# A change to a kernel

A Trainium2 kernel in raw Bass for eight cores. Each change is traced through the code before it is run; then its result is given, and at the end why.

## The inputs

From the reference program:

~~~python
D_MODEL = 2048
BATCH = 4
SEQ = 2048
DEPTH = 1
DEC_BATCH = 128
DEC_SEQ = 1
PAST_LEN = 16384
D_MIX = D_MODEL
D_GDN = D_MIX // 2
D_POOL = D_MIX - D_GDN
GDN_HEAD_DIM = 128
GDN_HEADS = D_GDN // GDN_HEAD_DIM
D_QKV = 3 * D_GDN
CONV_W = 4
CHUNK = 64
POOL_WINDOWS = (2, 4, 8, 16)
POOL_GROUPS = len(POOL_WINDOWS)
POOL_GROUP_DIM = D_POOL // POOL_GROUPS
POOL_BUF = max(POOL_WINDOWS) - 1
D_FF = 4 * D_MODEL
N_IN = D_QKV + D_GDN + 2 * GDN_HEADS + D_POOL
EPS = 1e-6
def setup_inputs(seed: int = 0) -> dict:
    key = jax.random.key(seed)
    ks = jax.random.split(key, 20)
    f32 = jnp.float32
    nrm = lambda k, shape, scale: jax.random.normal(k, shape, f32) * scale
    gain = lambda k, n: 1.0 + 0.05 * jax.random.normal(k, (DEPTH, n), f32)
    return {
        "x_prompt": nrm(ks[0], (BATCH, SEQ, D_MODEL), 1.0),
        "x_sample": nrm(ks[1], (DEC_BATCH, DEC_SEQ, D_MODEL), 1.0),
        "state_gdn": nrm(ks[2], (DEPTH, DEC_BATCH, GDN_HEADS, GDN_HEAD_DIM, GDN_HEAD_DIM), 0.1),
        "state_conv": nrm(ks[3], (DEPTH, DEC_BATCH, CONV_W - 1, D_QKV), 1.0),
        "state_pool": nrm(ks[4], (DEPTH, DEC_BATCH, POOL_BUF, D_POOL), 1.0),
        "norm_pre_mix": gain(ks[5], D_MODEL),
        "w_in": nrm(ks[6], (DEPTH, D_MODEL, N_IN), D_MODEL ** -0.5),
        "conv_w": nrm(ks[7], (DEPTH, CONV_W, D_QKV), CONV_W ** -0.5),
        "a_log": jnp.log(jax.random.uniform(ks[8], (DEPTH, GDN_HEADS), f32, 1.0, 16.0)),
        "dt_bias": nrm(ks[9], (DEPTH, GDN_HEADS), 0.1),
        "norm_gdn_out": gain(ks[10], GDN_HEAD_DIM),
        "w_pool": nrm(ks[11], (DEPTH, POOL_GROUPS, POOL_GROUP_DIM, POOL_GROUP_DIM), POOL_GROUP_DIM ** -0.5),
        "pool_scale": 1.0 + 0.1 * jax.random.normal(ks[12], (DEPTH, D_POOL), f32),
        "w_out": nrm(ks[13], (DEPTH, D_MIX, D_MODEL), D_MIX ** -0.5),
        "norm_post_mix": gain(ks[14], D_MODEL),
        "norm_pre_mlp": gain(ks[15], D_MODEL),
        "w_up": nrm(ks[16], (DEPTH, D_MODEL, D_FF), D_MODEL ** -0.5),
        "w_down": nrm(ks[17], (DEPTH, D_FF, D_MODEL), D_FF ** -0.5),
        "norm_post_mlp": gain(ks[18], D_MODEL),
    }
~~~

## The kernel

This version passes the check below. Parts that the changes do not touch are left out, as marked.

~~~python
from contextlib import ExitStack
import numpy as np
import concourse.bass as bass
import concourse.mybir as mybir
from concourse.bass_utils import run_bass_kernel_spmd
F32 = mybir.dt.float32
BF16 = mybir.dt.bfloat16
AF = mybir.ActivationFunctionType
ALU = mybir.AluOpType
D = 2048
NIN = 5136
TP = 1024
# ... lines 13 to 19 left out
UB = ((0, 347), (347, 347), (694, 346))
# ... lines 21 to 34 left out
KQVN = {"q": 0, "k": 1, "v": 2}
# ... lines 36 to 39 left out
DV_A = ["A"] + ["Z%d" % l for l in LEV] + ["kd"]
DV_B = ["A"] + ["Z%d" % l for l in LEV] + ["kd", "intra"]
# ... lines 42 to 67 left out
SV = ([x + str(h) + str(q) for h in H2 for x, q4 in (("x", 3), ("a", 5)) for q in range(q4)]
      + ["z%d%d%d" % (a, q, x) for a in H2 for q in H2 for x in H2]
      + ["m0", "m1", "sil", "sq", "nrm", "qs", "gd0", "gd1", "eb", "qk", "qkc", "kq0", "kq1", "ks", "dl0", "dl1", "dl2", "os0", "qk2", "os1", "osq",
         "rso", "os2", "os3", "mix", "dt0", "dt1"] + ["p%d%d" % (g, x) for g in range(4) for x in H2] + ["ke0", "ke1"])
SA = ["e0", "e1", "e2", "l0", "l1", "b0", "b1", "eg", "r0", "r1"] + ["pl%d" % k for k in range(8)]
SP = (["x%d%d" % (h, q) for h in H2 for q in range(3)] + ["z%d%d" % (a, q) for a in H2 for q in H2] + ["sq", "gd", "qk"]
      + ["S%d" % t for t in range(TS)] + ["os", "t0", "t1", "pl"])
sv_ = lambda name: SV.index(name) + 1
# ... lines 76 to 79 left out
class Plan:
    def __init__(self):
        self.items, self.units, self.banks = [], [], []
        self.last = {}
        self.rot = {}
        self.n = dict(cv=0, v=0, kk=0, raw=0, u=0, pp=0, tr=0)
        self.acc_user = {}
    def take(self, ph, sem, cnt):
        prev = self.last.get(ph)
        self.last[ph] = (sem, cnt)
        return prev
    def unit(self, kind, c0):
        self.units.append(dict(kind=kind, c0=c0, end=None))
        return len(self.units) - 1
    def wbank(self, u, low, high, sem, cnt, **kw):
        k = self.rot.get((low, high), 0)
        self.rot[(low, high)] = k + 1
        ph = low + k % (high - low)
        b = dict(idx=len(self.banks), unit=u, ph=ph, prev=self.take(ph, sem, cnt), **kw)
        self.banks.append(b)
        if u is not None:
            self.units[u]["end"] = b["idx"] + 1
        return b
    def proj(self, kind, h, part, bi, u, j):
        t0, n = BLK[bi]
        s = dict(kind=kind, h=h, part=part, bi=bi, t0=t0, n=n, unit=u, j=j, smp=16 if (part == 1 and bi == 2) else 0,
                 halo=0 if kind == "gate" else (16 if kind == "u" else 4), first=(h % 4 == 0 and bi == 0))
        c = self.n
        if kind in KQVN:
# ... lines 109 to 111 left out
            s["acc_free"] = self.acc_user.get(s["cv"] % 4)
# ... lines 113 to 119 left out
        elif kind == "gate":
# ... lines 121 to 127 left out
        if s["smp"] and kind != "gate":
            c["raw"] += 1
        s["bank"], s["done"] = len(self.banks), done
        self.banks.append(dict(idx=s["bank"], unit=u))
        self.units[u]["end"] = s["bank"] + 1
        return s
    def assign(self):
        k, odd = 0, 0
        for x in self.items:
            if x[0] == "nt":
                g = 2 * x[1] + x[2]
                if x[1] < 8:
                    x[3].append((3 + g % 4, ("x_hT", g - 3) if g >= 4 else None))
                else:
                    x[3].append((6, ("x_hT", g) if g > 16 else ("ab_dv", 6)))
            elif x[0] == "pq" and x[2] == 0:
# ... lines 144 to 150 left out
            elif x[0] == "pp":
                x[1]["prev"] = self.take(2, "pp_ac", x[1]["k"] + 1)
    def blocks(self, lst):
        out, todo = [], {}
        for b, spec in enumerate(lst + [None] * 5):
            if spec is not None:
                (kind, h, part, bi, u, j, new, done) = spec
                s = self.proj(kind, h, part, bi, u, j)
                s["new"] = new
                steps = {}
                if kind in KQVN:
                    steps = {"pc1": (1, 0), "pc2": (1, 1), "pc3": (1, 2), "ps0": (1, 3), "ps1": (2, 0), "ps2": (2, 1), "pm": (2, 2)}
                elif kind == "gate":
                    steps = {"ps0": (1, 0), "ps1": (1, 1), "ps2": (1, 2), "pm": (1, 2)}
                if kind == "k":
                    steps.update(pn0=(2, 3), pn1=(3, 1), pn2=(3, 2), pn3=(3, 3), pn4=(4, 0))
                for x, (db, q) in steps.items():
                    todo.setdefault((b + db, q), []).append((x, s))
            for qi in range(4):
                if spec is not None:
                    out.append(("pq", s, qi))
                out += todo.pop((b, qi), [])
            if spec is not None:
                if done:
                    out.append(("w", u))
                if kind == "u" and j == 1:
                    for dch in H2:
                        todo.setdefault((b + 1, 1 + 2 * dch), []).append(("pp", dict(g=h // 2, bi=bi, k=c2(self, "pp", 1), u=s["u"], dch=dch)))
                out.append(("slot", b))
        return out
    def units_of(self, kind, part, hs, c0, order="block"):
        us = [self.unit("w_in", c0 + h * 128) for h in hs[::2]]
        seq = [(ui, j, bi) for ui in range(len(us)) for j in H2 for bi in range(3)]
        if order == "block":
            seq = [(ui, j, bi) for bi in range(3) for ui in range(len(us)) for j in H2]
        if kind == "u":
            seq = [(ui, j, bi) for ui in range(len(us)) for bi in range(3) for j in H2]
        out = []
        for i, (ui, j, bi) in enumerate(seq):
            out.append((kind, hs[2 * ui + j], part, bi, us[ui], j, all(x[0] != ui for x in seq[:i]), all(x[0] != ui for x in seq[i + 1:])))
        return out
    def chunk(self, n):
        main = n >= 16
        lane = 3 + n % 2
        bank = lambda sem, cnt: (lane, self.take(lane, sem, cnt))
        gd, ga = "gd%d" % (n % 2), "ga%d" % (n % 2)
        n1 = [("gK", n) + bank(gd, V_(n, "A")), ("gI", n) + bank(ga, A_(n, "IL"))]
        n2 = []
        for l in LEV:
            (n1 if l < 3 else n2).append(("gW", n) + bank(ga, A_(n, "W%d" % l)) + (l,))
            (n1 if l < 3 else n2).append(("gZ", n) + bank(gd, V_(n, "Z%d" % l)) + (l,))
        n2 += [("gk", n), ("gD", n) + bank(gd, V_(n, "kd"))]
        if main:
            n2.append(("gQ", n) + bank(gd, V_(n, "intra")))
        if n + 2 < 32:
            n2.append(("gf", n + 2))
        return n1, n2
    def chain(self, n):
        main = n >= 16
        bank = lambda sem, cnt: (5, self.take(5, sem, cnt))
        c = [("gX", n) + bank("ca", CA_(n, "X")), ("gy", n) + bank("ca", CA_(n, "y")), ("gS", n) + bank("cd", CD_(n, "S"))]
        if main:
            c.append(("go", n, 6, self.take(6, "cd", CD_(n, "Fin"))))
        c.append(("gB", n))
        if main:
            c += [("gR", n) + bank("ca", CA_(n, "Ln")), ("gF", n)]
        return c
def c2(pl, k, n):
# ... lines 219 to 224 stand in the diff
    pos, acc = [0] * len(lists), [0.0] * len(lists)
    while any(pos[k] < len(l) for k, l in enumerate(lists)):
        k = min((k for k, l in enumerate(lists) if pos[k] < len(l)), key=lambda k: acc[k] / tot[k])
        x = lists[k][pos[k]]
        out.append(x)
# ... lines 230 to 247 stand in the diff
        out, b = [], 0
        for x in items:
            if lo <= b < hi:
                out.append(x)
            if x[0] == "slot":
                b += 1
        return out
    def pre(t, last):
        return ntile(t) + ([("x", t + 2), ("na", t + 2)] if t + 2 < last else [])
    second = {}
    W_Q, W_K, W_V, W_G, W_U = 0, 1024, 2048, 3072, 4112
    G0, G1 = [0, 1, 2, 3], [4, 5, 6, 7]
    it += [("x", 0), ("x", 1), ("na", 0), ("na", 1), ("w", None)]
    allb = pl.blocks(pl.units_of("k", 0, G0, W_K)
                     + pl.units_of("v", 0, G0, W_V) + pl.units_of("k", 0, G1, W_K) + pl.units_of("v", 0, G1, W_V)
                     + pl.units_of("k", 1, G0, W_K) + pl.units_of("v", 1, G0, W_V) + pl.units_of("q", 1, G0, W_Q)
                     + pl.units_of("gate", 1, G0, W_G) + pl.units_of("k", 1, G1, W_K) + pl.units_of("v", 1, G1, W_V) + pl.units_of("q", 1, G1, W_Q)
                     + pl.units_of("gate", 1, G1, W_G) + pl.units_of("u", 1, list(range(8)), W_U))
    for t in range(3):
        it += pre(t, 8)
    it += weave(slots(allb, 0, 4), pre(3, 8) + pre(4, 8) + pre(5, 8))
# ... lines 269 to 297 stand in the diff
    for ph in range(8):
        pl.last[ph] = None
    wo = [pl.unit("w_out", (x // 2, x % 2)) for x in range(3)]
    for p, n4 in [(p, n4) for n4 in range(4) for p in H2] + [(p, n4) for p in range(2, 9) for n4 in range(4)]:
        t = MID[p]
        b = pl.wbank(wo[min(2 * n4 + 1, 2)] if n4 < 2 else None, 2, 8, "o_ev", len(out) + 1)
        if n4 == 0:
            pl.units[wo[0]]["end"] = b["idx"] + 1
        out.append(dict(bank=b["idx"], n4=n4, t=t, p=p, i=len(out)))
        if t == 8 and n4 == 3:
            for q in range(4):
                comb.append(dict(bank=pl.wbank(None, 2, 8, "z_cb", len(comb) + 1)["idx"], q=q))
    def comb4(low):
        for q in range(4):
            comb.append(dict(bank=pl.wbank(None, low, 8, "z_cb", len(comb) + 1)["idx"], q=q))
    for G in range(8):
        us = [pl.unit("w_up", G * 1024 + k * 256) for k in range(4)]
        order = [(k, c0, n, j) for k in range(4) for j in H2 for c0, n in UB]
        if G == 0:
            order = [(k, c0, n, j) for c0, n in UB for k in H2 for j in H2] + order[12:]
        seen = set()
        for k, c0, n, j in order:
            b = pl.wbank(us[k], 2 if G == 0 and k < 2 and c0 < 694 else 0, 8, "f_re", len(up) + 1)
            up.append(dict(bank=b["idx"], i=len(up), unit=us[k], G=G, fc=k * 2 + j, j=j, c0=c0, n=n, new=k not in seen))
            seen.add(k)
        if G < 7:
            for n4 in range(4):
                w = pl.unit("w_down", (G, n4))
                for i in range(9):
                    b = pl.wbank(w, 0, 8, "f_dn", len(down) + 1)
                    down.append(dict(bank=b["idx"], i=len(down), unit=w, G=G, n4=n4, t=i, new=(i == 0)))
        else:
            for i in (8, 0, 1, 2, 3, 4, 5, 6, 7):
                for n4 in (2, 3, 0, 1):
                    b = pl.wbank(None, 0, 8, "f_dn", len(down) + 1)
                    down.append(dict(bank=b["idx"], i=len(down), unit=None, G=G, n4=n4, t=i, new=False))
                if i == 0:
                    comb4(0)
    return pl, out, up, down, comb
def build_program():
# ... lines 338 to 365 left out
    NV, NK, NCV, NPP, NUB = PL.n["v"], PL.n["kk"], PL.n["cv"], PL.n["pp"], PL.n["u"]
    with ExitStack() as st:
        sb = lambda n, s, d: st.enter_context(nc.sbuf_tensor(n, s, d))
        SEM = {}
        def sem(n):
            SEM[n] = st.enter_context(nc.semaphore(n))
            return SEM[n]
        pb = [st.enter_context(nc.psum_tensor("pb%d" % i, [128, 512], F32)) for i in range(8)]
# ... lines 374 to 420 left out
        for lane in H2:
            Ep.append(a1f(512))
            o = off[0]
            Em.append(a1f(512))
            IL.append(arena1b[:, 2 * o:2 * o + 512])
            Wb.append(arena1b[:, 2 * o + 512:2 * o + 1024])
            for lst in (Eb, DTB, DTBs, At, kg, qg, kd, intra):
                lst.append(a1b(512))
        Xb, yb, osq, qsq = (a1b(512) for _ in range(4))
        rsw, rg = a1f(512), a1f(512)
        acc = [a1f(400) for _ in range(4)]
# ... lines 432 to 434 left out
        assert off[0] <= 25152, off[0]
        uraw, uA, uB = [acc[0], acc[1]], rs, rk
        uw = [[acc[2 + k].bitcast(BF16)[:, x * 400:(x + 1) * 400] for x in H2] for k in H2]
# ... lines 438 to 457 left out
        assert o <= 6144, o
# ... lines 459 to 471 left out
        nrm = arena1[:, 18688:20736]
# ... lines 473 to 490 left out
        gp, ga, gd, gq, ge, fa, fo, gk = ([sem(x + "0"), sem(x + "1")] for x in ("gp", "ga", "gd", "gq", "ge", "fa", "fo", "gk"))
        cp, ca, cd, co, wp_d = sem("cp"), sem("ca"), sem("cd"), sem("co"), sem("wp_d")
        t_pe, t_dv, t_tl, t_out = sem("t_pe"), sem("t_dv"), sem("t_tl"), sem("t_out")
        s_p, s_v, s_a, dl_d = sem("s_p"), sem("s_v"), sem("s_a"), sem("dl_d")
# ... lines 495 to 512 left out
        V_END = sv_("ke1")
# ... lines 514 to 519 left out
        W_OUT0 = [i for i, u in enumerate(UNITS) if u["kind"] == "w_out"][0]
        def wo_tile(x):
            return wbuf[(W_OUT0 + x) % NW] if x < 3 else wox[x - 3]
        def w_tile(s):
            if s["unit"] is not None:
# ... lines 525 to 528 left out
        for it in ITEMS:
            if it[0] == "pq" and it[2] == 3:
                s = it[1]
                key = (s["kind"], s["part"], s["h"] // 4, s["bi"])
                if s["kind"] == "k":
                    DONE[key] = s["kk"] + 1
                elif "v" in s:
                    DONE[key] = s["v"] + 1
                else:
                    ud += 2 + s["h"] // 2 + (2 if s["bi"] == 0 else 0)
# ... lines 539 to 544 left out
        block = st.enter_context(nc.Block())
        @block.tensor
        def _(e):
            def free(prev):
                if prev is not None:
                    e.wait_ge(SEM[prev[0]], prev[1])
            def quarter(s, qi):
# ... lines 552 to 557 left out
                c0 = HC + s["t0"] - s["halo"]
                n = s["n"] + s["halo"] + s["smp"]
# ... lines 560 to 635 left out
            for it in ITEMS:
                k = it[0]
                if k == "pq":
                    quarter(it[1], it[2])
                elif k == "nt":
                    ntile(it[1], it[2], it[3][0])
                elif k == "pn1":
# ... lines 643 to 647 left out
                elif k == "ab1":
# ... lines 649 to 660 left out
                elif k == "ab2":
                    part = it[1]
                    e.wait_ge(ab_ac, 12 if part else 4)
                    e.wait_ge(ab_dv, 11 if part else 2)
                    e.matmul(out=pb[6][:, 0:64], lhsT=utri[:], rhs=gw[:], start=True, stop=True)
                    e.matmul(out=pb[6][:, 64:128], lhsT=onesf[:], rhs=gw[:], start=True, stop=True).then_inc(ab_mm, 1)
                elif k == "ab3":
                    part = it[1]
                    e.wait_ge(ab_dv, 14 if part else 5)
                    e.wait_ge(ab_ac, 14 if part else 6)
                    e.transpose(out=pb[6][0:64, 0:128], in_=gcs[:], identity=identf[:]).then_inc(ab_mm, 1)
                elif k == "pp":
                    s = it[1]
                    t0, n = BLK[s["bi"]]
                    e.wait_ge(u_dv, U_END[s["u"]])
                    e.wait_ge(u_dv, U_END[s["u"] - 1])
                    if s["k"] == 0:
                        e.wait_ge(wp_d, 16)
                    free(s["prev"])
                    for x in H2:
                        ins = e.matmul(out=pb[2][:, 0:n], lhsT=wpl[:, s["g"], x, s["dch"] * 128:(s["dch"] + 1) * 128],
                                       rhs=uw[(s["u"] // 2) % 2][x][:, 0:n], start=(x == 0), stop=(x == 1))
                    ins.then_inc(pp_mm, 1)
                elif k == "sx":
                    h, q = it[1], it[2]
                    e.wait_ge(st_d[h], 16)
                    e.wait_ge(ab_dv, 6)
                    i6 = 3 * h + q
                    if i6 >= 2:
                        e.wait_ge(s_v, sv_("x%d%d" % ((i6 - 2) // 3, (i6 - 2) % 3)))
                    for x in range(4):
                        ins = e.transpose(out=pb[6][:, (i6 % 2) * 256 + x * 48:(i6 % 2) * 256 + (x + 1) * 48], in_=stc[h][:, (q * 4 + x) * 128:(q * 4 + x + 1) * 128],
                                          identity=identf[0:48, 0:48])
                    ins.then_inc(s_p, 1)
                elif k == "sz":
                    a, q = it[1], it[2]
                    e.wait_ge(st_d[a], 32)
                    e.wait_ge(s_v, sv_("z%d%d1" % ((2 * a + q - 1) // 2, (2 * a + q - 1) % 2)) if a + q else sv_("x12"))
                    for x in range(4):
                        ins = e.transpose(out=pb[6][:, x * 120:(x + 1) * 120], in_=spc[a][:, (q * 4 + x) * 128:(q * 4 + x + 1) * 128],
                                          identity=identf[0:120, 0:120])
                    ins.then_inc(s_p, 1)
                elif k == "sF":
                    e.wait_ge(s_v, sv_("sq"))
                    free(bank7)
                    e.matmul(out=pb[7][:, 256:512], lhsT=onesb[:], rhs=sqs[:, :, :].rearrange("p c t -> p (c t)"), start=True, stop=True).then_inc(s_p, 1)
                elif k == "sH":
                    e.wait_ge(s_v, sv_("gd1"))
                    e.wait_ge(s_a, sa_("l0"))
                    e.matmul(out=pb[7][:, 256:512], lhsT=onesf[0:16, :], rhs=gd_[:, :, :, :].rearrange("t a h u -> t (a h u)"), start=True,
                             stop=True).then_inc(s_p, 1)
                elif k == "sJ":
                    e.wait_ge(s_v, sv_("qk"))
                    e.wait_ge(s_a, sa_("eg"))
                    e.matmul(out=pb[7][:, 256:384], lhsT=onesf[:], rhs=qk[:, :, :].rearrange("p h t -> p (h t)"), start=True, stop=True).then_inc(s_p, 1)
                elif k == "sS":
                    t = it[1]
                    e.wait_ge(s_v, sv_("kq1"))
# ... lines 719 to 722 left out
                elif k == "sL":
                    e.wait_ge(s_v, sv_("osq"))
                    e.matmul(out=pb[7][:, 256:384], lhsT=onesb[:], rhs=sqs[:, 0:8, :].rearrange("p h t -> p (h t)"), start=True, stop=True).then_inc(s_p, 1)
                elif k == "sO":
                    e.wait_ge(s_v, sv_("dt0") if it[1] else sv_("mix"))
# ... lines 728 to 730 left out
                elif k == "sP":
                    e.wait_ge(s_v, sv_("p31"))
# ... lines 733 to 737 left out
                elif k[0] == "g" and k not in ("gf", "gk", "gB", "gF"):
# ... lines 739 to 743 left out
                    if k == "gK":
# ... lines 745 to 748 left out
                    elif k == "gD":
                        free(prev)
                        heads(lambda h, s: e.transpose(out=pbh[ph][:, s], in_=KT[g][:, h, t0:t0 + 128], identity=identb[:])).then_inc(gp[l], 1)
                    elif k == "gI":
                        e.wait_ge(gd[l], V_(n, "A"))
# ... lines 754 to 758 left out
                    elif k == "gQ":
# ... lines 760 to 763 left out
                    elif k == "gW":
# ... lines 765 to 772 left out
                    elif k == "gZ":
# ... lines 774 to 776 left out
                    elif k == "gX":
                        e.wait_ge(gk[l], OG_(n, "kg"))
# ... lines 779 to 788 left out
                    elif k == "gy":
# ... lines 790 to 793 left out
                    elif k == "go":
                        e.wait_ge(ca, CA_(n, "y"))
                        e.wait_ge(gd[l], V_(n, "intra"))
                        e.wait_ge(gk[l], OG_(n, "qg"))
# ... lines 798 to 802 left out
                    elif k == "gS":
# ... lines 804 to 807 left out
                    elif k == "gR":
# ... lines 809 to 876 left out
        def _(e):
            def conv(s, jj):
                ps = pb[BANKS[s["bank"]]["ph"]]
                ch, a = KQVN[s["kind"]] * 8 + s["h"], acc[s["cv"] % 4][:, 0:s["n"]]
# ... lines 881 to 884 left out
                cw = pvec[:, PV_CONV + ch * 4 + jj:PV_CONV + ch * 4 + jj + 1]
                e.scalar_tensor_tensor(out=a, in0=ps[:, 1 + jj:1 + jj + s["n"]], scalar=cw, in1=a, op0=ALU.mult, op1=ALU.add).then_inc(p_tp, 1)
            def silu(s):
# ... lines 888 to 890 left out
                if s["kind"] == "gate":
                    n += s["smp"]
                    if s["first"] and s["h"] == 0:
# ... lines 894 to 897 left out
                a = acc[s["cv"] % 4][:, 0:n]
# ... lines 899 to 902 left out
                if s["first"] and s["part"]:
# ... lines 904 to 906 left out
            def knorm(s):
                kk, g = s["kk"], s["h"] // 4
                e.wait_ge(n_ln, 2 * kk + 2)
                if s["first"] and s["part"]:
                    for l in H2:
                        e.wait_ge(gp[l], P_(8 * g + 6 + l, "D"))
                e.tensor_tensor(out=KT[g][:, s["h"] % 4, s["t0"]:s["t0"] + s["n"]], in0=acc[s["cv"] % 4][:, 0:s["n"]], in1=rk[kk % 2][:, 0:s["n"]],
                                op=ALU.mult).then_inc(n_kh, 1)
            def pool_in(s):
# ... lines 916 to 920 left out
                while q < win:
# ... lines 922 to 933 left out
                if s["bi"] == 0:
# ... lines 935 to 943 left out
            def post(i, z, fv, xres):
# ... lines 945 to 947 left out
                e.scalar_tensor_tensor(out=fv[0:r, :], in0=fv[0:r, :], scalar=rs_, in1=nrm[0:r, :], op0=ALU.mult, op1=ALU.mult).then_inc(z_st, 1)
# ... lines 949 to 954 left out
            def merge(c, dst):
                e.wait_ge(mm, c["bank"] + 1)
                e.tensor_copy(out=dst[0:16, c["q"] * 512:(c["q"] + 1) * 512], in_=pb[BANKS[c["bank"]]["ph"]][0:16, 0:512]).then_inc(z_cb, 1)
# ... lines 958 to 969 left out
            for it in ITEMS:
                k = it[0]
                if k == "pq" and it[2] == 3:
# ... lines 973 to 976 left out
                elif k == "pm":
                    silu(it[1])
                elif k == "pn4":
                    knorm(it[1])
                elif k == "na":
# ... lines 982 to 985 left out
                elif k == "nt":
# ... lines 987 to 992 left out
                elif k == "hc":
# ... lines 994 to 996 left out
                elif k == "ab1":
# ... lines 998 to 1014 left out
                elif k == "ab2":
# ... lines 1016 to 1023 left out
                elif k == "ab3":
# ... lines 1025 to 1030 left out
                elif k == "sx":
                    h, q = it[1], it[2]
                    e.wait_ge(s_p, sp_("x%d%d" % (h, q)))
                    if h:
                        e.wait_ge(s_v, sv_("a04"))
                    c0 = ((3 * h + q) % 2) * 256
                    e.tensor_copy(out=stT[:, q * 4:q * 4 + 4, :], in_=pb[6][:, c0:c0 + 192].rearrange("p (k t) -> p k t", k=4)).then_inc(s_v, 1)
                elif k == "sy":
                    h = it[1]
                    stv = stT.rearrange("p c (t j) -> p c t j", j=3)
                    hc = slice(12 * h, 12 * h + 12)
                    e.wait_ge(s_v, sv_("x%d2" % h))
                    for jj in range(3):
                        cw = cwv[:, hc, jj:jj + 1].to_broadcast([128, 12, 16])
                        if jj == 0:
                            e.tensor_tensor(out=spre[:, hc, :], in0=stv[:, :, :, 0], in1=cw, op=ALU.mult).then_inc(s_v, 1)
                        else:
                            e.wait_ge(s_v, sv_("a%d%d" % (h, 2 * jj - 2)))
                            e.tensor_tensor(out=sttmp, in0=stv[:, :, :, jj], in1=cw, op=ALU.mult).then_inc(s_v, 1)
                            e.wait_ge(s_v, sv_("a%d%d" % (h, 2 * jj - 1)))
                            e.tensor_tensor(out=spre[:, hc, :], in0=spre[:, hc, :], in1=sttmp, op=ALU.add).then_inc(s_v, 1)
                elif k == "sz":
# ... lines 1053 to 1059 left out
                elif k == "sA":
                    e.wait_ge(cp, CP_(23, "S"))
                    e.tensor_tensor(out=smp, in0=rawtail[:, 0:24, 16:32], in1=cwv[:, :, 3:4].to_broadcast([128, 24, 16]), op=ALU.mult).then_inc(s_v, 1)
                    e.wait_ge(s_v, sv_("m0"))
                    e.tensor_tensor(out=smp, in0=smp, in1=spre[:], op=ALU.add).then_inc(s_v, 1)
                elif k == "sE":
                    e.wait_ge(s_a, sa_("e2"))
                    e.tensor_tensor(out=smp, in0=smp, in1=stmp, op=ALU.mult).then_inc(s_v, 1)
                    e.wait_ge(s_v, sv_("sil"))
                    e.tensor_tensor(out=sqs, in0=smp[:, 0:16, :], in1=smp[:, 0:16, :], op=ALU.mult).then_inc(s_v, 1)
                elif k == "sG":
                    e.wait_ge(s_a, sa_("l1"))
                    e.tensor_tensor(out=smp[:, 0:16, :], in0=smp[:, 0:16, :], in1=stmp[:, 0:16, :], op=ALU.mult).then_inc(s_v, 1)
                    e.wait_ge(s_v, sv_("nrm"))
                    e.tensor_scalar_mul(out=smp[:, 0:8, :], in0=smp[:, 0:8, :], scalar1=128.0 ** -0.5).then_inc(s_v, 1)
                elif k == "sH":
# ... lines 1076 to 1079 left out
                elif k == "sI":
                    e.wait_ge(s_a, sa_("eg"))
                    e.tensor_copy(out=egb[:, 1, :, :].rearrange("p h t -> p (h t)"), in_=pb[7][:, 384:512]).then_inc(s_v, 1)
                elif k == "sJ":
                    e.wait_ge(s_v, sv_("qs"))
                    e.tensor_tensor(out=qk, in0=smp[:, 0:8, :], in1=smp[:, 8:16, :], op=ALU.mult).then_inc(s_v, 1)
                elif k == "sK":
# ... lines 1087 to 1090 left out
                elif k == "sL":
# ... lines 1092 to 1094 left out
                    e.wait_ge(s_v, sv_("ks"))
                    e.tensor_tensor(out=dl, in0=ksq[:, :, :, 0], in1=egb[:, 0, :, :], op=ALU.mult).then_inc(s_v, 1)
                    e.wait_ge(s_v, sv_("dl0"))
                    e.tensor_tensor(out=dl, in0=smp[:, 16:24, :], in1=dl, op=ALU.subtract).then_inc(s_v, 1)
                    e.wait_ge(s_v, sv_("dl1"))
                    e.tensor_tensor(out=dl, in0=dl, in1=egb[:, 1, :, :], op=ALU.mult).then_inc(s_v, 1)
                    e.tensor_tensor(out=osT, in0=ksq[:, :, :, 1], in1=egb[:, 0, :, :], op=ALU.mult).then_inc(s_v, 1)
                    e.wait_ge(s_v, sv_("os0"))
                    e.tensor_tensor(out=qk, in0=qk, in1=dl, op=ALU.mult).then_inc(s_v, 1)
                    e.wait_ge(s_v, sv_("qk2"))
                    e.tensor_tensor(out=osT, in0=osT, in1=qk, op=ALU.add).then_inc(s_v, 1)
                    e.wait_ge(s_v, sv_("os1"))
                    e.tensor_tensor(out=sqs[:, 0:8, :], in0=osT, in1=osT, op=ALU.mult).then_inc(s_v, 1)
                elif k == "sM":
# ... lines 1109 to 1111 left out
                elif k == "sN":
                    e.wait_ge(s_a, sa_("r1"))
                    e.tensor_tensor(out=osT, in0=osT, in1=rso, op=ALU.mult).then_inc(s_v, 1)
                    e.wait_ge(s_v, sv_("os2"))
                    e.tensor_scalar_mul(out=osT, in0=osT, scalar1=pvec[:, PV_GDNOUT:PV_GDNOUT + 1]).then_inc(s_v, 1)
                    e.wait_ge(s_v, sv_("os3"))
                    e.wait_ge(p_mul, DONE["gate", 1, 1, 2])
                    e.tensor_tensor(out=mixT[:, 0:8, TP:NM], in0=osT, in1=mixT[:, 0:8, TP:NM], op=ALU.mult).then_inc(s_v, 1)
                elif k == "sO":
                    e.wait_ge(s_p, sp_("t%d" % it[1]))
                    e.tensor_copy(out=dtm[:, it[1] * 512:(it[1] + 1) * 512], in_=pb[7][0:16, :]).then_inc(s_v, 1)
                elif k == "sP":
                    e.wait_ge(p_raw, PL.n["raw"])
                    for g in range(4):
# ... lines 1126 to 1128 left out
                        e.wait_ge(s_v, sv_("p%d0" % g))
# ... lines 1130 to 1135 left out
                elif k[0] == "g" and k not in ("gf", "gk", "gB"):
                    n = it[1]
                    part, g, c, l = where(n)
                    main = part == 1
                    t0, w0 = c * 128, ws(n)
                    ps = h4(pb[it[2]][:, :]) if len(it) > 2 else None
                    if k == "gK":
                        e.wait_ge(gp[l], P_(n, "K"))
                        if main:
# ... lines 1145 to 1149 left out
                        e.tensor_tensor(out=h4(At[l]), in0=ps, in1=h4((DTBs if main else DTB)[l]), op=ALU.mult).then_inc(gd[l], 1)
                    elif k == "gD":
# ... lines 1152 to 1154 left out
                        e.wait_ge(ab_ac, 14 if main else 6)
                        e.tensor_tensor(out=h4(kd[l]), in0=h4(pbh[it[2]][:, 0:512]), in1=bch(kde[part][:, w0:w0 + 4]), op=ALU.mult).then_inc(gd[l], 1)
                    elif k == "gQ":
# ... lines 1158 to 1160 left out
                    elif k == "gZ":
# ... lines 1162 to 1165 left out
                    elif k == "gS":
# ... lines 1167 to 1175 left out
                    elif k == "gF":
# ... lines 1177 to 1216 left out
            for p in range(9):
                if MID[p] == 8:
                    for c in COMB[0:4]:
                        merge(c, ffr[p % 3])
# ... lines 1221 to 1248 left out
                        e.tensor_copy(out=dv, in_=pb[BANKS[s["bank"]]["ph"]][:, 0:512]).then_inc(f_dn, 1)
# ... lines 1250 to 1252 left out
                        e.tensor_tensor(out=dv, in0=dv, in1=pb[BANKS[s["bank"]]["ph"]][:, 0:512], op=ALU.add).then_inc(f_dn, 1)
# ... lines 1254 to 1263 left out
        def _(e):
            def tap0(s):
                ps = pb[BANKS[s["bank"]]["ph"]]
                ch = KQVN[s["kind"]] * 8 + s["h"]
                e.wait_ge(mm, s["bank"] + 1)
                if s["smp"]:
                    e.activation(out=rawtail[:, ch, :], in_=ps[:, 4 + 240:4 + 272], func=AF.Copy).then_inc(p_raw, 1)
                if s["acc_free"]:
                    e.wait_ge(SEM[s["acc_free"][0]], s["acc_free"][1])
                e.activation(out=acc[s["cv"] % 4][:, 0:s["n"]], in_=ps[:, 1:1 + s["n"]], func=AF.Copy,
                             scale=pvec[:, PV_CONV + ch * 4:PV_CONV + ch * 4 + 1]).then_inc(p_t0, 1)
# ... lines 1275 to 1293 left out
            def ksquare(s):
# ... lines 1295 to 1298 left out
                e.activation(out=sq[kk % 2][:, 0:n], in_=acc[s["cv"] % 4][:, 0:n], func=AF.Square).then_inc(n_sq, 1)
# ... lines 1300 to 1311 left out
            for it in ITEMS:
# ... lines 1313 to 1380 left out
                elif k == "gf":
# ... lines 1382 to 1384 left out
                    if n >= 2:
                        e.wait_ge(gk[l], OG_(n - 2, "qg", "kg"))
# ... lines 1387 to 1389 left out
                    if n >= 2:
                        e.wait_ge(gd[l], V_(n - 2, "intra", "A"))
# ... lines 1392 to 1395 left out
                elif k == "sB":
                    e.wait_ge(s_v, sv_("m1"))
# ... lines 1398 to 1418 left out
                elif k == "sM":
                    e.wait_ge(s_v, sv_("rso"))
# ... lines 1421 to 1423 left out
                elif k == "sP":
                    e.wait_ge(s_p, sp_("pl"))
# ... lines 1426 to 1464 left out
            def square_in(i, z, src, junk):
# ... lines 1466 to 1468 left out
                st = zst[0:r, z % 2:z % 2 + 1]
                if z:
                    e.wait_ge(z_ss, z)
                e.activation(out=junk[0:r, :], in_=src[0:r, :], func=AF.Square, accum_out=st).then_inc(z_rs, 1)
                e.wait_ge(z_rs, 2 * z + 1)
                e.activation(out=st, in_=st, func=AF.Ln, scale=1.0 / D, bias=epst[0:r, 0:1]).then_inc(z_rs, 1)
                e.wait_ge(z_rs, 2 * z + 2)
                e.activation(out=st, in_=st, func=AF.Exp, scale=-0.5).then_inc(z_ss, 1)
# ... lines 1477 to 1525 left out
        def _(e):
            def aff(t, pattern, cm, op, fill, k):
                e.wait_ge(c_pool, k)
                e.affine_select(out=t[:], in_=t[:], pattern=pattern, compare_op=op, fill=fill, base=0, channel_multiplier=cm).then_inc(c_pool, 1)
# ... lines 1530 to 1535 left out
            def w_load(i):
                u = UNITS[i]
                if i >= NW:
                    e.wait_ge(mm, UNITS[i - NW]["end"])
# ... lines 1540 to 1562 left out
            for it in ITEMS:
# ... lines 1564 to 1578 left out
                elif k == "wx":
                    e.wait_ge(mm, UNITS[N1 - 1]["end"])
                    for x in range(3, 7):
                        w_out_in(x // 2, x % 2, wox[x - 3], w_x[x - 3])
                elif k == "gf":
# ... lines 1584 to 1589 left out
                    if part:
                        e.wait_ge(fa[l], FA_(n, "DTB"))
                        if n >= 18:
                            e.wait_ge(gd[l], V_(n - 2, "A"))
                        e.tensor_tensor(out=h4(DTBs[l]), in0=h4(DTB[l]), in1=bc4(ustr[:]), op=ALU.mult).then_inc(fo[l], 1)
                elif k == "gk":
                    n = it[1]
                    part, g, c, l = where(n)
                    main, t0 = part == 1, c * 128
# ... lines 1599 to 1601 left out
                    e.tensor_tensor(out=h4(kg[l]), in0=KT[g][:, :, t0:t0 + 128], in1=h4(Eb[l]), op=ALU.mult).then_inc(gk[l], 1)
                    if main:
# ... lines 1604 to 1606 left out
                        e.tensor_tensor(out=h4(qg[l]), in0=QT[g][:, :, t0:t0 + 128], in1=h4(Eb[l]), op=ALU.mult).then_inc(gk[l], 1)
                elif k == "gK":
                    n = it[1]
                    part, g, c, l = where(n)
                    e.wait_ge(gd[l], V_(n, "A"))
# ... lines 1612 to 1614 left out
                elif k == "gR":
# ... lines 1616 to 1618 left out
                    e.wait_ge(p_mul, done("gate", n))
# ... lines 1620 to 1632 left out
            for n4 in H2:
                e.wait_ge(mm, UNITS[NU - NW + n4]["end"])
                w_down_in(7, n4, wbuf[(NU + n4) % NW], w_l[1 + n4])
        @block.sync
        def _(e):
            for it in ITEMS:
# ... lines 1639 to 1659 left out
                elif k == "sT":
                    t = it[1]
                    if t < 2:
                        for l in H2:
                            e.wait_ge(gp[l], P_(22 + l, "Q"))
                            e.wait_ge(gk[l], OG_(22 + l, "qg"))
# ... lines 1666 to 1668 left out
                elif k == "sO" and it[1] == 1:
                    e.wait_ge(s_v, sv_("dt1"))
# ... lines 1671 to 1688 left out
            e.dma_start(out=nrm, in_=nrm_post.ap()[0]).then_inc(z_n[0], 16)
# ... lines 1690 to 1709 left out
            e.dma_start(out=nrm, in_=nrm_post.ap()[1]).then_inc(z_n[1], 16)
# ... lines 1711 to 1745 left out
def _prep(inputs):
# ... lines 1747 to 1759 left out
    for c in range(8):
# ... lines 1761 to 1769 left out
        for g in range(4):
            pos = s * TP + np.arange(16)
            rows[RB_INVC + g * 16:RB_INVC + (g + 1) * 16] = 1.0 / np.minimum(pos + 1, 2 << g)
        m = dict(shared)
        m.update(xall=xall, rows_bc=np.broadcast_to(rows, (128, RB)).copy(),
                 st_gdn=f("state_gdn")[0, c * TS:(c + 1) * TS], st_conv=f("state_conv")[0, c * TS:(c + 1) * TS].reshape(TS * 3, 3072),
                 st_pool=f("state_pool")[0, c * TS:(c + 1) * TS].reshape(TS * 15, 1024))
# ... lines 1777 to 1779 left out
def kernel(**inputs):
# ... lines 1781 to 1788 left out
    pp = np.zeros((1, 4, 15, 1024), np.float32)
# ... lines 1790 to 1805 left out
~~~

## The check

Each version is built for the chip and then run in the instruction-level simulator with its race detector on. The run must end, and the outputs must be finite and agree with the reference within bounds. A version can fail by a data race, a semaphore race, a deadlock, NaN or inf, wrong values, a read of memory that it has not written, or a refusal by the build. The simulator fills memory that was never written with NaN and refuses most reads of bytes that still belong to an earlier tile.

## Change 1, to the kernel above

~~~diff
--- before.py
+++ after.py
@@ -219,6 +219,16 @@
     pl.n[k] += n
     return pl.n[k] - n
 COST = dict(pq=0.75, nt=1.25, sS=2.5, sF=0.5, sO=1.5, sx=0.5, sz=0.6, ab1=8.0, pn1=0.2, pp=0.8, gK=0.4, gD=0.4, gI=0.8, gQ=0.4, gW=0.4, gZ=0.4, gX=0.8, gy=0.4, gS=0.4, go=0.8, gR=0.5)
+STEP = dict(nt=(1.1, "V", 1.1), na=(0, "A", 2.5, "V", 1.1), hc=(0, "V", 0.3), ab1=(8.0, "V", 0.4, "A", 1.5), ab2=(0.5, "V", 0.8, "A", 0.5), ab3=(0.3, "V", 0.3),
+            pc1=(0, "V", 0.57), pc2=(0, "V", 0.57), pc3=(0, "V", 0.57), ps0=(0, "A", 0.5), ps1=(0, "A", 0.5), ps2=(0, "A", 0.5), pm=(0, "V", 0.65),
+            pn0=(0, "A", 0.5), pn1=(0.3,), pn2=(0, "A", 0.53), pn3=(0, "A", 0.5), pn4=(0, "V", 0.55), pp=(0.7, "A", 0.6),
+            gf=(0, "A", 0.6, "P", 1.25, "A", 1.6, "P", 1.25), gK=(0.42, "V", 0.7, "P", 1.2), gI=(0.9, "A", 0.6), gW=(0.42, "A", 0.6), gZ=(0.42, "V", 0.7),
+            gk=(0, "P", 2.4), gD=(0.42, "V", 0.7), gQ=(0.42, "V", 0.7), gX=(0.9, "A", 0.6), gy=(0.42, "A", 0.6), gS=(0.42, "V", 1.4), go=(0.9, "A", 1.2),
+            gB=(0, "A", 0.6), gR=(0.7, "A", 1.2, "P", 1.2), gF=(0, "V", 0.7), sx=(0.6, "V", 0.4), sy=(0, "V", 1.5), sz=(0.6, "V", 0.8), sS=(2.2,),
+            sA=(0, "V", 0.8), sB=(0, "A", 0.5), sC=(0, "A", 0.5), sD=(0, "A", 0.5), sE=(0, "V", 0.8), sF=(0.5, "A", 0.8), sG=(0, "A", 0.5, "V", 0.6),
+            sH=(0.5, "V", 0.6), sI=(0, "A", 0.3, "V", 0.3), sJ=(0.3, "V", 0.3), sK=(0, "V", 0.7), sL=(0.3, "V", 2.2), sM=(0, "V", 0.3, "A", 0.6),
+            sN=(0, "V", 0.8), sO=(0.8, "V", 0.6))
+HOP = 0.25
 def weave(*lists):
     out = []
     tot = [max(sum(COST.get(x[0], 0.0) for x in l), 0.1) for l in lists]
@@ -230,18 +240,165 @@
         pos[k] += 1
         acc[k] += COST.get(x[0], 0.0)
     return out
+class Order:
+    def __init__(self, last):
+        self.t = dict(T=0.0, A=0.0, V=0.0, P=0.0)
+        self.end = {}
+        self.last = last
+        self.users = []
+    def key(self, x):
+        k = x[0]
+        if k == "pq":
+            return ("pq", x[1]["bank"], x[2])
+        if k[0] == "p":
+            return (k, x[1]["k"] if k == "pp" else x[1]["bank"])
+        if k in ("gW", "gZ"):
+            return (k, x[1], x[4])
+        if k == "nt":
+            return (k, x[1], x[2])
+        return x[:2] if k[0] == "g" else tuple(x)
+    def needs(self, x):
+        k = x[0]
+        if k == "pq":
+            if x[2] == 0 and len(self.users) >= 3:
+                return [self.users[-3]]
+            return []
+        if k[0] == "p" and k != "pp":
+            s = x[1]
+            b = s["bank"]
+            gate = s["kind"] == "gate"
+            before = dict(pc1=("pq", b, 3), pc2=("pc1", b), pc3=("pc2", b), ps0=("pq", b, 3) if gate else ("pc3", b), ps1=("ps0", b), ps2=("ps1", b),
+                          pm=("ps2", b), pn0=("pm", b), pn1=("pn0", b), pn2=("pn1", b), pn3=("pn2", b), pn4=("pn3", b)) if k in STEP else {}
+            r = [before[k]] if k in before else []
+            if s["first"] and s["part"]:
+                g = s["h"] // 4
+                if k == "pm" and s["kind"] in ("v", "q"):
+                    r.append(("gB", 8 * g + 7))
+                if k == "pn4":
+                    r += [("gD", 8 * g + 6), ("gD", 8 * g + 7)]
+            return r
+        if k == "na":
+            return [("sz", 1, 1)] if x[1] >= 8 else []
+        if k == "nt":
+            return [("na", x[1])]
+        if k == "wp":
+            return [("gF", 23)]
+        if k == "sA":
+            return [("gF", 23), ("gf", 25)]
+        if k == "sx":
+            return [("s0",)] + ([("sx", (3 * x[1] + x[2] - 2) // 3, (3 * x[1] + x[2] - 2) % 3)] if 3 * x[1] + x[2] >= 2 else [])
+        if k == "sz":
+            return [("s1",)] if x[1] + x[2] == 0 else [("sz", (2 * x[1] + x[2] - 1) // 2, (2 * x[1] + x[2] - 1) % 2)]
+        if k == "sS":
+            return [("sT", x[1])]
+        if k[0] != "g":
+            return []
+        n = x[1]
+        p, g, bi = n // 16, (n // 8) % 2, (n % 8) // 3
+        blk = lambda kind, step: (step, self.last[kind, p, g, bi])
+        main = n >= 16
+        r = []
+        if k == "gf":
+            r = [("ab3", p)] + ([("gZ", n - 2, 5)] if n >= 2 else [])
+        elif k == "gK":
+            r = [blk("k", "pn4"), ("gf", n)] + ([("gQ" if n >= 18 else "gD", n - 2)] if n >= 2 else []) + ([("gB", n - 3)] if n >= 3 else [])
+            if n >= 19:
+                r.append(("gF", n - 3))
+        elif k == "gI":
+            r = [("gK", n)]
+        elif k == "gW":
+            r = [("gI", n)] if x[4] == 0 else [("gZ", n, x[4] - 1)]
+        elif k == "gZ":
+            r = [("gW", n, x[4])]
+        elif k == "gk":
+            r = [("gf", n)] + ([("gF" if n >= 18 else "gB", n - 2)] if n >= 2 else []) + ([blk("q", "pm")] if main else [])
+        elif k == "gD":
+            r = [("gF" if n >= 18 else "gB", n - 2)] if n >= 2 else []
+        elif k == "gQ":
+            r = [blk("q", "pm")]
+        elif k == "gX":
+            r = [("gk", n), blk("v", "pm")] + ([("gB", n - 1)] if n else []) + ([("gF", n - 1)] if n >= 17 else [])
+        elif k == "gy":
+            r = [("gX", n), ("gZ", n, 5)]
+        elif k == "gS":
+            r = [("gy", n), ("gD", n)]
+        elif k == "go":
+            r = [("gy", n), ("gQ", n)]
+        elif k == "gB":
+            r = [("gS", n)]
+        elif k == "gR":
+            r = [("go", n), blk("gate", "pm")]
+        elif k == "gF":
+            r = [("gR", n)]
+        return r
+    def ready(self, x):
+        r = self.needs(x)
+        if any(y not in self.end for y in r):
+            return None
+        st = self.steps(x)
+        t = max([self.end[y] + HOP for y in r], default=0.0)
+        if x[0] in ("s0", "s1", "sT", "x") or not (st[0] or len(st) > 1):
+            return 0.0
+        return max(0.0, t - self.t["T"]) if st[0] else max(0.0, t - max(self.t["T"], self.t[st[1]]))
+    def steps(self, x):
+        if x[0] != "pq":
+            return STEP.get(x[0], (0,))
+        s = x[1]
+        pe = 0.78 * (s["n"] + s["halo"]) / 388
+        if x[2] < 3 or s["kind"] == "gate":
+            return (pe,)
+        if s["kind"] == "u":
+            return (pe, "A", 0.55, "V", 0.67 * (2 + s["h"] // 2))
+        return (pe, "A", 0.54)
+    def put(self, x):
+        st = self.steps(x)
+        t = max([self.end[y] + HOP for y in self.needs(x)], default=0.0)
+        if st[0]:
+            t = self.t["T"] = max(self.t["T"], t) + st[0]
+        for eng, us in zip(st[1::2], st[2::2]):
+            t = self.t[eng] = max(self.t[eng], t + HOP) + us
+        self.end[self.key(x)] = t + {"x": 7.0, "s0": 20.0, "s1": 12.0, "sT": 6.0}.get(x[0], 0.0) + (self.t["T"] if x[0] in ("x", "s0", "s1", "sT") else 0.0)
+        if x[0] == "pq" and x[2] == 0:
+            s = x[1]
+            self.users.append({"gate": ("pm", s["bank"]), "u": ("pq", s["bank"], 3)}.get(s["kind"], ("pc3", s["bank"])))
+    def merge(self, lists, share):
+        out = []
+        tot = [max(sum(self.steps(x)[0] for x in l), 0.1) for l in lists]
+        pos, acc, base = [0] * len(lists), [0.0] * len(lists), [None] * len(lists)
+        for l in lists:
+            assert len(l)
+        while any(pos[k] < len(l) for k, l in enumerate(lists)):
+            left = [k for k, l in enumerate(lists) if pos[k] < len(l)]
+            wait = {k: self.ready(lists[k][pos[k]]) for k in left}
+            open_ = [k for k in left if wait[k] is not None]
+            assert open_, [lists[k][pos[k]][:2] for k in left]
+            far = lambda k: base[k] + (share[k] - base[k]) * acc[k] / tot[k]
+            for k in open_:
+                if base[k] is None:
+                    base[k] = max(0.0, min([far(y) for y in left if base[y] is not None], default=0.0)) if out else 0.0
+            k = min(open_, key=lambda k: (wait[k] if wait[k] > 0.15 else 0.0, far(k)))
+            x = lists[k][pos[k]]
+            self.put(x)
+            out.append(x)
+            pos[k] += 1
+            acc[k] += self.steps(x)[0]
+        return out
 def tables():
     pl = Plan()
     it = pl.items
     def ntile(t):
         return [("nt", t, half, []) for half in H2]
-    def gdn(p0):
-        out = []
+    def streams(p0):
+        lanes, ch = [[], []], []
         for n in range(8 * p0, 8 * p0 + (8 if p0 < 3 else 10)):
+            if n - 1 in second:
+                lanes[(n - 1) % 2] += second.pop(n - 1)
             if n < 32:
                 first, second[n] = pl.chunk(n)
-            out += weave(first if n < 32 else [], second.pop(n - 1, []), pl.chain(n - 2) if n >= 2 else [])
-        return out
+                lanes[n % 2] += first
+            if n >= 2:
+                ch += pl.chain(n - 2)
+        return lanes[0], lanes[1], ch
     def abs_(part):
         return [("ab1", part), ("ab2", part), ("ab3", part)]
     def slots(items, lo, hi):
@@ -269,29 +426,28 @@
     it += weave(slots(allb, 4, 8), pre(6, 8) + pre(7, 8))
     it += weave(slots(allb, 8, 13), abs_(0))
     it += [("gf", 0), ("gf", 1)]
+    last = {}
+    for x in allb:
+        if x[0] == "pq" and x[2] == 3:
+            last[x[1]["kind"], x[1]["part"], x[1]["h"] // 4, x[1]["bi"]] = x[1]["bank"]
+    order = Order(last)
+    for x in it:
+        order.put(x)
     early = [("s0",)] + [x for h in H2 for x in [("sx", h, q) for q in range(3)] + [("sy", h)]]
     early += [("s1",)] + [("sz", a, q) for a in H2 for q in H2]
-    it += weave(slots(allb, 13, 48) + [("x", 8), ("x", 9), ("na", 8), ("na", 9)], gdn(0), [("-",)] + early)
+    it += order.merge([slots(allb, 13, 48) + [("x", 8), ("x", 9), ("na", 8), ("na", 9)], early, *streams(0)], [1.0, 0.7, 1.0, 1.0, 1.0])
     nrm = [("hc",)] + pre(8, 17) + pre(9, 17) + pre(10, 17)
     nrm += weave(slots(allb, 48, 52), pre(11, 17) + pre(12, 17) + pre(13, 17))
     nrm += weave(slots(allb, 52, 56), pre(14, 17) + pre(15, 17) + pre(16, 17))
     nrm += weave(slots(allb, 56, 68), abs_(1)) + slots(allb, 68, 84)
-    it += weave(nrm, gdn(1))
-    it += weave(slots(allb, 84, 132), gdn(2))
+    it += order.merge([nrm, *streams(1)], [1.0] * 4)
+    it += order.merge([slots(allb, 84, 132), *streams(2)], [1.0] * 4)
     late = [("s" + x,) for x in "ABCDEFGHIJ"] + [("sT", 0), ("sT", 1), ("sK",)]
     for t in range(TS):
         late += [("sS", t)] + ([("sT", t + 2)] if t + 2 < TS else [])
     late += [("sL",), ("sM",), ("sN",), ("sO", 0), ("sO", 1)]
-    g3 = gdn(3)
-    cut3 = [x for x, i in enumerate(g3) if i == ("gB", 23)][0] + 1
-    w3 = slots(allb, 132, 144) + [("wp",)] + slots(allb, 144, 168) + [("wx",)] + slots(allb, 168, 999)
-    costs = [sum(COST.get(x[0], 0.0) for x in l) for l in (g3[:cut3], g3)]
-    acc, part = 0.0, 0
-    while acc < sum(COST.get(x[0], 0.0) for x in w3) * 1.15 * costs[0] / costs[1]:
-        acc += COST.get(w3[part][0], 0.0)
-        part += 1
-    it += weave(w3[:part], g3[:cut3])
-    it += weave(weave(w3[part:], late), g3[cut3:])
+    w3 = slots(allb, 132, 144) + [("wp",)] + slots(allb, 144, 999) + [("wx",)]
+    it += order.merge([w3, late, *streams(3)], [0.85, 1.0, 1.0, 1.0, 1.0])
     it += [("sP",), ("sQ",)]
     pl.assign()
     out, up, down, comb = [], [], [], []
~~~

### Trace

1. The hunks in order.
- Hunk 1 adds `STEP` and `HOP`, cost tables read only while the item list is made.
- Hunk 2 adds class `Order` (a simulated clock, `needs`, `merge`) and replaces `gdn` with `streams`, which returns two lane lists and a chain list.
- - Hunk 3 seeds `order` with the first items and puts four `order.merge` calls in place of `weave` calls. It drops `("-",)`, drops the `cut3`/`part` split, and moves `("wx",)` to the end of `w3`.
- No engine body, buffer, shape or semaphore count changes. Only the order of `ITEMS` changes, and every engine walks that one list.

2. What can break is therefore narrow. One case is a wait on an increment made by a later item. Another is items whose counts share a semaphore changing places. A third is a reuse that was ordered only by position. New operands or space do not arise.

3. Lane counts. `gd[l]`, `ga[l]`, `gp[l]` are per lane, and `DV_B` fixes the order A, Z0.., kd, intra. For n=0, `streams(0)` puts `first` in lane 0. At n=1, `second.pop(0)` goes to lane 0 before `first` of 1 goes to lane 1. At n=2, second(1) joins lane 1 and first(2) joins lane 0. At n=8, in the next call, second(7) is still in `second` and goes to lane 1. At n=32, second(31) is added; at n=33 nothing is left. Each lane holds first(n), second(n), first(n+2), so each lane's semaphores count in the old order. `take(lane, ...)` is called from `chunk(n)` in that same order, so `prev` of banks 3 and 4 is right.

4. Chain counts. `ch` receives chain(0), chain(1), up to chain(31) across the four calls. `merge` keeps every list's own order, so `cp`, `ca`, `cd` and banks 5 and 6 keep theirs.

5. `s_p` and `s_v` are shared by early, late and `sP`, and `s_a` by late and `sP`. Early is all in the first merge, late in the last, and `sP` after it. Inside early the order is x00 to x02, then a00 to a04, then h=1, then z, matching `SV`. No two lists of one merge increment these counts.

6. Does the builder itself stop? `put` indexes `self.end[y]` with no guard when seeding `it`. For a `pq` quarter 0 the need is `users[-3]`, for a k block `("pc3", b-3)`; `pc3` is placed at (b+1, quarter 2), which is before block b+3. `nt` needs `na`, placed by `pre` two tiles ahead. `gf` 0 needs `("ab3", 0)`, which is in `abs_(0)`, earlier in the list. No KeyError appears. The keys `("gW", n, x[4])` agree with the tuples, where index 4 is l. `("gZ", n, 5)` presumes that `LEV` ends at 5; that line is left out.

7. Can the merge assert? gf(16) sits in second(14) and needs `("ab3", 1)`, in `nrm` of that same merge. The `pn4` of the first G1 k block in part 1 needs gD 14 and 15, and the `pm` of the first v block needs gB 15; both are in `streams(2)`. `wp` and `sA` need gF 23, in `streams(3)`. gF(23) needs gR(23), which needs the gate `pm` of group 0, blocks 84 to 95, already emitted. No cycle appears among these.

8. Reuse within a lane. gf(n) on ScalarE waits `OG_(n - 2, "qg", "kg")` and `V_(n - 2, "intra", "A")`. In second(n-2), gk, gD and gQ come before gf(n), so both precede it. Does gk(n) overwrite kg before gX(n-2) reads it? `needs` holds gk until gB or gF of n-2 is emitted, and the engine waits remain as they were. gD is held the same way for kd.

9. Suspicion: could gK(n) run ahead of chain n-2 and wait on it? `needs` gives gB(n-3), and gF(n-3) from 19, not n-2. In the old weave at step n, gK(n) and gI(n) came before gy(n-2): after gK the lane stands at 0.4/3.6 = 0.11, while the chain stands at 0.8/2.9 = 0.28 after gX. PE at gI waits `V_(n, "A")`. A DVE wait in gK(n) on gy(n-2) would have stopped the passing version, so there is none. The Pool half of gK has three lines left out, which could hold a wait on a chain step. The need on n-3 fits such a wait, but the printed lines do not show it. This place stays open as a risk, with no fault found.

10. `sT` has no need of its own, yet sync waits `P_(22 + l, "Q")` and `OG_(22 + l, "qg")`. Could PE's `sS` 0 come before gQ(23)? `sA` needs `("gf", 25)`, which ends second(23), after gk(23) and gQ(23). `sT` follows `sA` in `late`, so both counts are emitted first. Closed.

11. `sN` on DVE waits `p_mul` at `DONE["gate", 1, 1, 2]`, and `needs` gives it nothing. That gate's last `pm` falls in block 144, after `wp`. Can `late` reach `sN` before it? At gF 23, chain 22 and 23 of ten are done, progress about 0.2, and `w3` at 0.85 share stands near block 140. `late` opens with its base at the lowest progress and climbs to 1.0 over sixteen `sS` of 2.2. `sN` is near 1.0, while block 144 is near 0.85·12/36 = 0.28. `w3` is not held after `wp` except by its own steps, and `merge` picks the list furthest behind among those with the least wait. The `pm` comes well before `sN`. This holds by margin, not by a need.

12. Bank 7 in `late`: `sF` does `free(bank7)`, whose definition is left out. The old split put `late` after about 0.22·1.15 = 0.25 of `w3`, near block 141; the new start is near 140. A dependence on position would meet about the same blocks. All k blocks, the only ones with `pn` steps, end at block 107.

13. Bank 6: `sx` and `sz` use it in the first merge, and `nt` 8 follows in `nrm`. `na` 8 now needs sz(1,1), so DVE takes the last `sz` reads before `na` 8. `go` starts at chunk 16, in `streams(2)`, after every `nt` and `ab` item.

14. `wx` now follows the trailing `pp` items. Its wait on `UNITS[N1 - 1]["end"]` is on earlier quarters, and a later load is no less safe for the buffers it overwrites. `wp` still precedes every `pp` in `w3`, so `wp_d` can be met.

15. Weighing: lane and chain orders that carry counts are kept, and the cross-list waits that are printed either have a need or a wide margin. The riskiest access is `sN` with its `p_mul` wait, closed by the pick in `merge` of the least advanced list among those with the least wait; next is gK against the lagging chain, where lines are left out. If it fails, a deadlock is the likeliest form. The forecast is a pass.

Verdict before the run: it passes the check (chance of passing: 73 in 100).

### Result

The version failed with a data race.

~~~text
PsumBankConflict: PSUM bank conflict (core 0): DVE READ(pb6) and the earlier PE WRITE(pb6) both use PSUM bank 6, partitions 0-31, and nothing orders them: the earlier instruction is PE instruction #563 and engine DVE is only synchronized with PE instructions through #555.
Prior Instruction I-718 :  PE Matmult out=[dt.float32@pb6_set+400:[[512, 128], [1, 48]]] in=[dt.float32@identf_set:[[128, 48], [1, 48]], dt.float32@arena1_set+9088:[[25152, 48], [1, 128]]] start_tensor_calc=True stop_tensor_calc=True is_transpose=True tile_size=(64, 128) tile_position=(0, 0)  update:S[s_p]++1
Current Instruction I-15439 : DVE TensorCopy out=[dt.float32@arena1_set+11264:[[25152, 128], [1, 192]]] in=[dt.float32@pb6_set:[[512, 128], [1, 192]]]  update:S[s_v]++1
~~~

## Trying a fix

The message names a DVE read of pb6 from column 0 and an earlier PE write from column 400, which is 256 + 3 * 48: the last transpose of an odd `sx`. An even `sx` copy therefore meets a neighbouring `sx` in the other half of bank 6. The pair is probably q 0 and q 1 of h 0: DVE is synchronized through PE #555, while the write is #563. PE waits only for the copy two steps back, which protects columns but not the bank. Replacing the first `weave` by `order.merge` with `early` set this off, as waits between neighbours no longer happen to order them. The repair has to make every `sx` write wait for the preceding copy. The PE wait supplies that for any item order; spacing would not. The printed `sz` already waits for its predecessor.

~~~diff
--- before.py
+++ after.py
@@ -843,6 +843,6 @@
                     e.wait_ge(ab_dv, 6)
                     i6 = 3 * h + q
-                    if i6 >= 2:
-                        e.wait_ge(s_v, sv_("x%d%d" % ((i6 - 2) // 3, (i6 - 2) % 3)))
+                    if i6 >= 1:
+                        e.wait_ge(s_v, sv_("x%d%d" % ((i6 - 1) // 3, (i6 - 1) % 3)))
                     for x in range(4):
                         ins = e.transpose(out=pb[6][:, (i6 % 2) * 256 + x * 48:(i6 % 2) * 256 + (x + 1) * 48], in_=stc[h][:, (q * 4 + x) * 128:(q * 4 + x + 1) * 128],
~~~

Each `sx` write now follows the preceding DVE copy, and each copy already follows its own transposes through `s_p`, so all six pairs on bank 6 are ordered. The awaited copy belongs to an earlier item, so no cycle arises, and no count, item or buffer changes. The stronger wait covers the old one. The main risk is another dependence on position in the merged order, hidden so far by this early stop, especially in left-out lines. Chance of passing: 71 in 100.

The patched version passed the check.

The run confirms that a PE wait on the preceding copy cures the fault in the simulator; the patched version was not run on a chip. It gives up the overlap of one `sx`'s transposes with the previous `sx`'s copy, which one shared bank never allowed safely. The reordering stays. `needs` still names the item two back for `sx`, so the model understates this wait; naming the item one back would match.

## Why change 1 failed

The PSUM page of the Trainium skill decides it: guard by bank and quadrant, not by address. Before the change only waits of the work that `weave` put between the `sx` items kept neighbours ordered. The page measures a TensorE write against a VectorE read in one bank and quadrant, disjoint columns included, as `PSUM_COLLISION`, mostly with wrong data read, so a chip would be harmed if the two overlap.

The trace in hindsight. Step 13 went wrong. It treated bank 6 as `sx` and `sz` together against `nt`, and rested on "`na` 8 now needs sz(1,1)". It never set one `sx` against the next. The alternation `(i6 % 2) * 256` was never quoted or weighed. Step 2 had named "a reuse that was ordered only by position", and this was one.

Two printed places showed it: `if i6 >= 2:` leaves `i6` = 1 without a wait on a copy, and the new `needs` for `sx` asks only for the item two back, so `merge` may put neighbours close together. The patched version changes only the first, which was enough.

In the passing kernel `weave` spread `early` by cost: 0.5 of 5.4 per `sx`, against about 105 for 35 blocks, or roughly 13 quarters between neighbours.

Step 15 weighed printed waits that might not be met, not a wait that was missing between neighbours of one list. Its riskiest access, `sN`, was the wrong one, and its likeliest form of failure, a deadlock, was wrong too, as was its forecast of a pass. Step 7 has a harmless slip: it puts `gD` 14 in `streams(2)`, but second(14) is added at n=15, in `streams(1)`.

To carry over. When a change only reorders instructions, take each PSUM bank that two engines use and check that waits order any two of their accesses that touch the same 32-partition quadrant of it, whichever columns they name and the first trips included. For a bank used in column halves by two engines, a write must follow the other engine's previous read of the other half too if both touch the same 32-partition quadrant, not just the previous read of the same columns.
